# Two-layer hybrid of state-space scan, attention and feed-forward, prompt and samples

A Trainium2 kernel in Tile, and a series of changes to it. Each change is traced through the code, then its result is given.

The kernel runs two layers over 1024 prompt tokens and 32 sample tokens, held as eight [128, 1056] tiles and worked in three column blocks of 352. Weights arrive by DMA, are split into a high and a low F32R part, and `mm3` multiplies them with split activations into PSUM banks of tag `g`. Generators such as `steps`, `prep`, `ssd` and `stream` are queued in `Flow` and advanced one yield at a time between projection blocks, using the five banks of tag `p`. Each `ssd(j)` handles two heads: it builds the decay tiles, the chunk states `H` and the sums `py`, and updates `y`. Tiles share slots by tag, and the framework derives the waits between conflicting accesses from the recorded reads and writes.

## The inputs

The reference program's inputs, by name, type and shape:

~~~text
x_prompt: float32 [1, 1024, 1024]
x_sample: float32 [8, 4, 1024]
cache_win_k: float32 [2, 8, 128, 2, 64]
cache_win_v: float32 [2, 8, 128, 2, 64]
state_conv: float32 [2, 8, 3, 1536]
state_ssm: float32 [2, 8, 16, 64, 128]
norm_mix: float32 [2, 1024]
w_in: float32 [2, 1024, 3344]
q_norm: float32 [2, 64]
k_norm: float32 [2, 64]
sinks: float32 [2, 8]
conv_w: float32 [2, 4, 1536]
conv_b: float32 [2, 1536]
dt_bias: float32 [2, 16]
a_log: float32 [2, 16]
d_skip: float32 [2, 16]
ssm_norm: float32 [2, 1024]
w_out: float32 [2, 1536, 1024]
norm_ffn: float32 [2, 1024]
w_gate_up: float32 [2, 1024, 5632]
w_down: float32 [2, 2816, 1024]
~~~

## The kernel

This version passes the check below. Parts that the changes do not touch are left out, as marked.

~~~python
from collections import deque
from contextlib import ExitStack
import numpy as np
import concourse.bass as bass
import concourse.tile as tile
from concourse import mybir
from concourse._compat import with_exitstack
F32 = mybir.dt.float32
F32R = mybir.dt.float32r
I32 = mybir.dt.int32
AF = mybir.ActivationFunctionType
ALU = mybir.AluOpType
AX = mybir.AxisListType
P = 128
L = 2
D = 1024
S = 1024
NB = 8
NS = 32
T = S + NS
TW = 352
NT = 3
KD = 8
FF = 2816
EPS = 1e-6
THETA = 10000.0
PAST = 2048
NEG = -1e30
FBLOCKS = (5, 5, 4, 4, 4)
IN_ORDER = "d x10 x8 x0 x1 x2 z0 x3 z1 x11 z2 x9 x4 z3 x5 z4 x6 z5 x7 z6 v z7 k q0 q1 q2 q3".split()
LATE = [(0, 1), (1, 1), (2, 1), (3, 1), (4, 2), (6, 2)]
AHEAD = 1
WB = 5
BACC = dict(dynamic_dma_scratch_size=1024)
Q0, K0, V0, Z0, X0, DT0 = 0, 512, 640, 768, 1792, 3328
def _shape_constants():
# ... lines 37 to 61 left out
    pos = np.concatenate([np.arange(S), np.tile(PAST + np.arange(4), NB)]).astype(np.float32)
# ... lines 63 to 67 left out
CONST, COFF, COSSIN = _shape_constants()
class Flow:
    def __init__(self, tc):
        self.tc, self.anchor = tc, None
        self.queue, self.slow, self.soon, self.open = deque(), deque(), [], set()
        self.pace = 2
    def push(self, name, gen, after=0):
        self.open.add(name)
        if after:
            self.soon.append([after, lambda: self.queue.append((name, gen))])
        else:
            self.queue.append((name, gen))
    def later(self, f, after=1):
        self.soon.append([after, f])
    def push_slow(self, name, gen, pace=2):
        self.pace = pace
        self.open.add(name)
        self.slow.append((name, gen))
# ... lines 86 to 95 left out
    def tick(self, n=1):
        due = []
        for e in self.soon:
            e[0] -= 1
            if e[0] < 0:
                due.append(e)
        for e in due:
            self.soon.remove(e)
            e[1]()
        for _ in range(n + (len(self.queue) > 1)):
            self.step()
        if self.slow and self.anchor:
            with self.tc.issue_after(self.anchor.ins):
                for _ in range(self.pace):
                    self.step(self.slow)
    def need(self, *names):
        while any(n in self.open for n in names):
            self.tick()
    def drain(self):
        while self.queue or self.soon or self.slow:
            self.tick()
def tsl(t):
    return slice(t * TW, (t + 1) * TW)
def psl(t):
    return slice(t * TW, min((t + 1) * TW, S))
@with_exitstack
def body(ctx: ExitStack, tc, A, outs):
    nc = tc.nc
    (y_p, y_s, o_wkp, o_wvp, o_convp, o_ssmp, o_wks, o_wvs, o_convs, o_ssms) = outs
    V, SC, G, TE, SY = nc.vector, nc.scalar, nc.gpsimd, nc.tensor, nc.sync
    sb = ctx.enter_context(tc.tile_pool(name="sb", bufs=1))
    ps = ctx.enter_context(tc.tile_pool(name="ps", bufs=1, space=bass.MemoryType.PSUM))
    dr = ctx.enter_context(tc.tile_pool(name="dr", bufs=1, space=bass.MemoryType.DRAM))
    count = [0]
    def mk(tag, shape, dtype=F32, bufs=1):
        count[0] += 1
        return sb.tile(shape, dtype, tag=tag, name=f"{tag}_{count[0]}", bufs=bufs)
    def slot(tag, shape, dtype=F32):
        return mk(tag, shape, dtype, 2 if tag[0] == "F" else 1)
    def bank(tag, bufs):
        count[0] += 1
        return ps.tile([P, 512], F32, tag=tag, name=f"{tag}_{count[0]}", bufs=bufs)
    def gbank():
        return bank("g", 3)
    def pbank():
        return bank("p", 5)
    def bigs():
        return [mk("big", [P, T], bufs=8) for _ in range(8)]
    cst = sb.tile([P, CONST.shape[1]], F32, name="cst")
# ... lines 145 to 147 left out
    def C(n):
        o, w = COFF[n]
        return cst[:, o:o + w]
    ident, tri, blk, ones = C("ident"), C("tri"), C("blk"), C("ones")
    x = bigs()
    xr = []
    def load_x(b):
        r = slot(("A0", "A1", "A2", "A3", "A4", "A5", "F3", "F3", "F2")[b], [P, D])
        if b < 8:
            SY.dma_start(out=r, in_=A["x_prompt"][0, b * P:(b + 1) * P, :])
        else:
            SY.dma_start(out=r[0:NS], in_=A["x_sample"].rearrange("b t d -> (b t) d"))
        xr.append(r)
    for b in range(3):
        load_x(b)
    vc = sb.tile([P, 176], F32, name="vc")
    pt = pbank()
    TE.transpose(pt[:, 0:16], gmr, ident[0:16, 0:16])
    V.tensor_copy(vc[:, 0:16], pt[:, 0:16])
    def col(i):
        return vc[:, i:i + 1]
    def g_mix(l, k): return col(l * 8 + k)
    def g_ffn(l, k): return col(16 + l * 8 + k)
    def g_ssm(l, k): return col(32 + l * 8 + k)
    def c_b(l, m): return col(48 + l * 12 + m)
    def g_q(l): return col(72 + l)
    def g_k(l): return col(74 + l)
    def c_w(l, w, m): return col(80 + (l * 4 + w) * 12 + m)
    flow = Flow(tc)
    flip = [0]
    def split(hi, lo, src, eng=None):
        SC.copy(hi, src)
        if eng is None:
            flip[0] += 1
            eng = V if flip[0] % 2 else G
        eng.tensor_tensor(lo, src, hi.bitcast(F32), op=ALU.subtract)
    wlist, wready, load = deque(), {}, [None]
    def load_next():
        k, (fill, nk, cw) = wlist.popleft()
        raw = mk("w", [P, nk, cw], bufs=WB)
        load[0] = fill(raw)
        hi = mk("whi", [P, nk, cw], F32R, bufs=3)
        lo = mk("w", [P, nk, cw], F32R, bufs=WB)
        SC.copy(hi, raw)
        G.tensor_tensor(lo, raw, hi.bitcast(F32), op=ALU.subtract)
        wready[k] = hi, lo
    def weights(key):
        while wlist and (key not in wready or len(wready) <= AHEAD):
            load_next()
        return wready.pop(key)
    def w_cols(w, l, r0, nk, c0, cw):
        src = w[l, r0:r0 + nk * P, c0:c0 + cw].rearrange("(k p) m -> p k m", p=P)
        return lambda raw: SY.dma_start(out=raw, in_=src)
    def mm3(out, w, c0, cw, xs, nk, start=True, stop=True):
        hi, lo = w
        c = slice(c0, c0 + cw)
        for k in range(nk):
            xh, xl = xs(k)
            TE.matmul(out, lhsT=hi[:, k, c], rhs=xh, start=(start and k == 0), stop=False)
            TE.matmul(out, lhsT=hi[:, k, c], rhs=xl, start=False, stop=False)
            TE.matmul(out, lhsT=lo[:, k, c], rhs=xh, start=False, stop=(stop and k == nk - 1))
    def act_tiles():
        return ([mk("ahi", [P, KD, TW], F32R, 3) for _ in range(NT)],
                [mk("alo", [P, KD, TW], F32R, 3) for _ in range(NT)])
    def rsqrt(tag, src, n, bufs=2, scale=1.0, room=None):
        p, w = src.shape
        v, y, a = (room[0:p, i] for i in range(3)) if room is not None else (mk(tag + c, [P, w], bufs=bufs)[0:p] for c in "vya")
        V.tensor_scalar(v, src, 1.0 / n, EPS, op0=ALU.mult, op1=ALU.add)
        V.tensor_scalar(y.bitcast(I32), v.bitcast(I32), 1, None, op0=ALU.arith_shift_right)
        V.tensor_scalar(y.bitcast(I32), y.bitcast(I32), -1, 0x5f3759df, op0=ALU.mult, op1=ALU.add)
        for i in range(3):
            V.tensor_tensor(a, y, y, op=ALU.mult)
            V.scalar_tensor_tensor(a, a, -0.5, v, op0=ALU.mult, op1=ALU.mult)
            V.scalar_tensor_tensor(y, a, 1.5, y, op0=ALU.add, op1=ALU.mult)
        if scale != 1.0:
            V.tensor_scalar(y, y, scale, None, op0=ALU.mult)
        return y
    def rstd_of(sq, n):
        w = sq.shape[-1]
        q = w // 4
        pt = pbank()
        for c in range(4):
            TE.matmul(pt[0:q, 16 * c:16 * c + 1], lhsT=sq[:, c * q:(c + 1) * q], rhs=ones[:, 0:1], start=True, stop=True)
        return rsqrt("r4", pt[0:q, 0:64:16], n)
    def on_all(y):
        q = y.shape[0]
        pt = pbank()
        for c in range(4):
            TE.transpose(pt[:, c * q:(c + 1) * q], y[:, c:c + 1].to_broadcast([q, P]), ident[0:q, 0:q])
        return pt[:, 0:4 * q]
    def on_heads(y):
        q = TW // 4
        pt = pbank()
        for a in range(2):
            ye = mk("R", [q, 4, 64], bufs=3)
            V.tensor_copy(ye, y[:, 4 * a:4 * a + 4].unsqueeze(2).to_broadcast([q, 4, 64]))
            for c in range(2):
                TE.transpose(pt[:, (2 * a + c) * q:(2 * a + c + 1) * q], ye[:, 2 * c:2 * c + 2, :].rearrange("p h d -> p (h d)"), ident[0:q, 0:q])
        return pt[:, 0:TW]
    def norm_sq(k, src, acc):
        if k == 0:
            SC.activation(acc, src, AF.Square)
        else:
            sq = mk("nsq", [P, TW], bufs=2)
            SC.activation(sq, src, AF.Square)
            V.tensor_tensor(acc, acc, sq, op=ALU.add)
    def norm_end(x, gcol, u, t, root):
        r = on_all(root)
        for k in range(KD):
            s = mk("nu", [P, TW], bufs=3)
            V.scalar_tensor_tensor(s, x[k][:, tsl(t)], gcol(k), r, op0=ALU.mult, op1=ALU.mult)
            split(u[0][t][:, k, :], u[1][t][:, k, :], s, G if k % 4 else V)
    def accs():
        return [mk("R", [P, 380], bufs=3)[:, 0:TW] for _ in range(NT)]
    def halves(u):
        return lambda t: lambda k: (u[0][t][:, k, :], u[1][t][:, k, :])
    def rows(pairs):
        return lambda t: lambda k: (pairs[k][0][:, tsl(t)], pairs[k][1][:, tsl(t)])
    def accumulate(x, name, nk, xs, norm=None, after=None):
        def one(m, t, w, c0):
            pt = gbank()
            mm3(pt[:, 0:TW], w, c0, P, xs(t), nk)
            d = x[m][:, tsl(t)]
            flow.anchor = V.tensor_tensor(d, pt[:, 0:TW], d, op=ALU.add)
            if norm:
                norm_sq(m, d, norm[2][t])
            flow.tick()
# ... lines 275 to 288 left out
                    def root(t=t):
                        y = rstd_of(acc[t], D)
                        flow.later(lambda: norm_end(x, gcol, u, t, y))
# ... lines 292 to 294 left out
    def spill(x, dst):
        for k in range(KD):
            SY.dma_start(out=dst[k * P:(k + 1) * P, :], in_=x[k])
    xd = [dr.tile([D, T], F32, name=f"xd{l}") for l in range(L)]
    acd = [dr.tile([16, S], F32, name=f"acd{l}") for l in range(L)]
    cbd = [dr.tile([2, NS, P], F32, name=f"cbd{l}") for l in range(L)]
    for l in range(L):
        def win_cols(c0, cw=P, l=l):
            return w_cols(A["w_in"], l, 0, KD, c0, cw), KD, cw
        def q_cols(i, l=l):
            win = A["w_in"][l].rearrange("(k p) m -> p k m", p=P)
            def fill(raw):
                for g in range(2):
                    c0 = Q0 + g * 256 + i * 64
                    d = SY.dma_start(out=raw[:, :, g * 64:g * 64 + 64], in_=win[:, :, c0:c0 + 64])
                return d
            return fill, KD, P
        def attn_rows(m, n, l=l):
            def fill(raw):
                for g in range(2):
                    d = SY.dma_start(out=raw[64 * g:64 * g + 64],
                                 in_=A["w_out"][l, g * 256:g * 256 + 256, m * P:(m + n) * P].rearrange("(i p) m -> p i m", p=64))
                return d
            return fill, 4, n * P
# ... lines 319 to 343 left out
    s9 = sb.tile([P, 9], F32, name="s9")
    V.memset(s9, 0.0)
    rb = slot("F2", [P, T])
    for t in range(NT):
# ... lines 348 to 353 left out
        def rows_to_columns(src):
            pt = pbank()
            for i, m in enumerate(n):
                TE.transpose(pt[:, i * P:i * P + m], src(i)[0:m], ident[0:m, 0:m])
            return pt[:, 0:w]
        for k in range(KD):
            pt = rows_to_columns(lambda i: xr[3 * t + i][:, k * P:(k + 1) * P])
            (SC.copy if k % 2 and t else V.tensor_copy)(x[k][:, c0:c0 + w], pt)
        y = rsqrt("r3", s9[:, 3 * t:3 * t + 3], D, bufs=1)
        SC.copy(rb[:, c0:c0 + w], rows_to_columns(lambda i: y[:, i:i + 1].to_broadcast([P, P])))
        for k in range(KD):
            s = mk("nu", [P, TW], bufs=3)
            V.scalar_tensor_tensor(s, x[k][:, tsl(t)], g_mix(0, k), rb[:, tsl(t)], op0=ALU.mult, op1=ALU.mult)
            split(u[0][t][:, k, :], u[1][t][:, k, :], s, V if k % 4 == 3 else G)
    vrow = slot("F1", [P, P])
    wrow = slot("F1", [P, P])
# ... lines 370 to 372 left out
    SY.dma_start(out=vrow[32:56], in_=A["conv_b"].rearrange("l (k p) -> (l k) p", p=P))
    for hh in range(2):
        SY.dma_start(out=vrow[56:58, hh * 64:hh * 64 + 64], in_=A["q_norm"])
        SY.dma_start(out=vrow[58:60, hh * 64:hh * 64 + 64], in_=A["k_norm"])
    SY.dma_start(out=wrow[0:96], in_=A["conv_w"].rearrange("l w (m p) -> (l w m) p", p=P))
    pt = pbank()
    TE.transpose(pt[:, 0:60], vrow[0:60], ident[0:60, 0:60])
    TE.transpose(pt[:, 80:176], wrow[0:96], ident[0:96, 0:96])
    V.tensor_copy(vc[:, 16:76], pt[:, 0:60])
    V.tensor_copy(vc[:, 80:176], pt[:, 80:176])
    h16 = sb.tile([16, 8], F32, name="h16")
    with nc.allow_non_contiguous_dma(reason="a few small vectors"):
        SY.dma_start(out=h16[:, 0:2], in_=A["dt_bias"].rearrange("l h -> h l"))
        SY.dma_start(out=h16[:, 2:4], in_=A["a_log"].rearrange("l h -> h l"))
        SY.dma_start(out=h16[:, 4:6], in_=A["d_skip"].rearrange("l h -> h l"))
        SY.dma_start(out=h16[0:8, 6:8], in_=A["sinks"].rearrange("l h -> h l"))
    bc16 = sb.tile([P, 48], F32, name="bc16")
    SY.dma_start(out=bc16[:, 0:32], in_=A["a_log"].rearrange("l h -> (l h)").partition_broadcast(P))
    SY.dma_start(out=bc16[:, 32:48], in_=A["sinks"].rearrange("l h -> (l h)").partition_broadcast(P))
    SC.activation(h16[:, 2:4], h16[:, 2:4], AF.Exp)
    V.tensor_scalar(h16[:, 2:4], h16[:, 2:4], -1.0, None, op0=ALU.mult)
    SC.activation(bc16[:, 0:32], bc16[:, 0:32], AF.Exp)
    V.tensor_scalar(bc16, bc16, -1.0, None, op0=ALU.mult)
    def sel(j):
        t = mk("sel", [16, 2, 64], bufs=2)
        G.tensor_copy(t, ident[0:16, 2 * j:2 * j + 2].unsqueeze(2).to_broadcast([16, 2, 64]))
        return t.rearrange("p h d -> p (h d)")
    dcol = sb.tile([P, 8, 2], F32, name="dcol")
    skc = sb.tile([P, 2, 2], F32, name="skc")
    pt = pbank()
    selk = slot("F2", [8, 2, 8, 4, 4])
    for g in range(2):
        V.tensor_copy(selk[:, g].rearrange("p a i t -> p a (i t)"),
                      ident[0:8, 4 * g:4 * g + 4].unsqueeze(2).to_broadcast([8, 4, 4]).unsqueeze(1).to_broadcast([8, 8, 4, 4]))
    for j in range(8):
        TE.matmul(pt[:, 2 * j:2 * j + 2], lhsT=sel(j), rhs=h16[0:16, 4:6], start=True, stop=True)
    for g in range(2):
        TE.matmul(pt[:, 16 + 2 * g:18 + 2 * g], lhsT=selk[:, g].rearrange("p a i t -> p (a i t)"), rhs=h16[0:8, 6:8], start=True, stop=True)
    V.tensor_copy(dcol, pt[:, 0:16].rearrange("p (j l) -> p j l", j=8))
    V.tensor_scalar(skc, pt[:, 16:20].rearrange("p (j l) -> p j l", j=2), -1.0, None, op0=ALU.mult)
    spill(x, xd[0])
    for l in range(L):
        def proj(*parts):
            ws = [weights((l, p[0])) for p in parts]
            for t in range(NT):
                for w, p in zip(ws, parts):
                    pt = gbank()
                    mm3(pt[0:p[1], 0:TW], w, 0, p[1], halves(u)(t), KD)
                    p[2](t, pt)
                    flow.tick()
        dtT = slot("A4", [16, T])
        W = P + NS
        dt, acum, wdec, endx = mk("dt", [P, W]), mk("acum", [P, P]), mk("wdec", [P, P]), mk("endx", [P, P])
        sr = mk("sr", [16, 96 + P])
        def steps():
            t1, t2 = (mk("nsq", [P, 2, TW // 2], bufs=2) for _ in range(2))
            zx, s1, s2, s3 = (t[:, i, 0:W] for t in (t1, t2) for i in range(2))
            V.memset(zx[:, P:W], 0.0)
            pt = pbank()
            for c in range(8):
                TE.transpose(pt[:, c * 16:(c + 1) * 16], dtT[0:16, c * P:(c + 1) * P], ident[0:16, 0:16])
            V.tensor_copy(zx[:, 0:P].rearrange("p (h c) -> p h c", h=16), pt[:, 0:P].rearrange("p (c h) -> p h c", h=16))
            V.tensor_copy(zx[0:16, P:W], dtT[:, S:T])
            V.scalar_tensor_tensor(s1, zx, -1.0, zx, op0=ALU.mult, op1=ALU.min)
            SC.activation(s1, s1, AF.Exp)
            V.tensor_scalar(s2, s1, 2.0, None, op0=ALU.add)
            V.reciprocal(s2, s2)
            V.tensor_tensor(s1, s1, s2, op=ALU.mult)
            V.tensor_tensor(s2, s1, s1, op=ALU.mult)
            V.tensor_scalar(s3, s2, 1.0 / 17.0, None, op0=ALU.mult)
            for n in (15, 13, 11, 9, 7, 5, 3):
                V.scalar_tensor_tensor(s3, s3, 1.0 / n, s2, op0=ALU.add, op1=ALU.mult)
            V.scalar_tensor_tensor(s3, s3, 1.0, s1, op0=ALU.add, op1=ALU.mult)
            V.tensor_scalar(s1, zx, 0.0, None, op0=ALU.max)
            V.scalar_tensor_tensor(dt, s3, 2.0, s1, op0=ALU.mult, op1=ALU.add)
            dtA = s1[:, 0:P]
            V.tensor_tensor(dtA.rearrange("p (h c) -> p h c", h=16), dt[:, 0:P].rearrange("p (h c) -> p h c", h=16),
                            bc16[:, l * 16:l * 16 + 16].unsqueeze(2).to_broadcast([P, 16, 8]), op=ALU.mult)
            yield
            pt = pbank()
            TE.matmul(pt[:, 0:P], lhsT=tri, rhs=dtA, start=True, stop=True)
            TE.matmul(pt[:, P:2 * P], lhsT=ones, rhs=dtA, start=True, stop=True)
            V.tensor_copy(acum, pt[:, 0:P])
            V.tensor_tensor(wdec, pt[:, P:2 * P], acum, op=ALU.subtract)
            SC.activation(wdec, wdec, AF.Exp)
            V.tensor_tensor(wdec, wdec, dt[:, 0:P], op=ALU.mult)
            SC.activation(endx, pt[:, P:2 * P], AF.Exp)
            yield
            pt = pbank()
            TE.transpose(pt[:, 0:P], acum, ident)
            acT = s2[:, 0:P]
            V.tensor_copy(acT, pt[:, 0:P])
            SY.dma_start(out=acd[l].rearrange("h (c q) -> (h c) q", q=P), in_=acT)
            dts = dt[0:16, P:W]
            sac = mk("sac", [16, NB, 4])
            V.tensor_scalar(sac.rearrange("p b t -> p (b t)"), dts, h16[:, 2 + l:3 + l], None, op0=ALU.mult)
            for t in range(1, 4):
                V.tensor_tensor(sac[:, :, t:t + 1], sac[:, :, t:t + 1], sac[:, :, t - 1:t], op=ALU.add)
            V.tensor_copy(sr[:, 0:32], dts)
            V.tensor_tensor(sr[:, 32:64].rearrange("p (b t) -> p b t", t=4), sac[:, :, 3:4].to_broadcast([16, NB, 4]), sac, op=ALU.subtract)
            SC.activation(sr[:, 32:64], sr[:, 32:64], AF.Exp)
            V.tensor_tensor(sr[:, 32:64], sr[:, 32:64], dts, op=ALU.mult)
            SC.activation(sr[:, 64:96], sac.rearrange("p b t -> p (b t)"), AF.Exp)
            s4 = sr[:, 96:96 + P].rearrange("p (b q s) -> p b q s", b=NB, q=4)
            for q in range(4):
                V.tensor_tensor(s4[:, :, q, :], sac[:, :, q:q + 1].to_broadcast([16, NB, 4]), sac, op=ALU.subtract)
            V.tensor_scalar(sr[:, 96:], sr[:, 96:], 0.0, None, op0=ALU.min)
            SC.activation(sr[:, 96:], sr[:, 96:], AF.Exp)
            V.tensor_tensor(sr[:, 96:], sr[:, 96:], C("m4")[0:16], op=ALU.mult)
            yield
        cstT = mk("cstT", [P, 12, 24])
        pt = pbank()
        for i in range(2):
            csr = slot("F1", [24, 768])
            SY.dma_start(out=csr, in_=A["state_conv"][l, :, :, i * 768:i * 768 + 768].rearrange("b t c -> (b t) c"))
            for m in range(6):
                TE.transpose(pt[:, (i * 6 + m) * 24:(i * 6 + m + 1) * 24], csr[:, m * P:(m + 1) * P], ident[0:24, 0:24])
        V.tensor_copy(cstT.rearrange("p m c -> p (m c)"), pt[:, 0:288])
        rc = mk("rc", [P, 12, 27])
        def conv(m, dst):
            prev = [None]
            def evac(t, pt):
                n = min(TW, S - t * TW)
                R = mk("R", [P, 380], bufs=3)
                if t == 0:
                    G.memset(R[:, 0:3], 0.0)
                else:
                    V.tensor_copy(R[:, 0:3], prev[0][:, TW:TW + 3])
                prev[0] = R
                SC.copy(R[:, 3:3 + n], pt[:, 0:n])
                todo = [(dst[:, psl(t)], lambda w: R[:, w:w + n])]
                if n < TW:
                    Rs = R[:, 3 + n:59 + n].rearrange("p (b t) -> p b t", t=7)
                    V.tensor_copy(Rs[:, :, 0:3], cstT[:, m, :].rearrange("p (b t) -> p b t", t=3))
                    SC.copy(Rs[:, :, 3:7], pt[:, n:TW].rearrange("p (b t) -> p b t", t=4))
                    todo.append((dst[:, S:T].rearrange("p (b t) -> p b t", t=4), lambda w: Rs[:, :, w:w + 4]))
                    G.tensor_copy(rc[:, m, 0:3], R[:, n:n + 3])
                    G.tensor_copy(rc[:, m, 3:27].rearrange("p (b t) -> p b t", t=3), Rs[:, :, 4:7])
                for d, r in todo:
                    SC.activation(d, r(0), AF.Identity, bias=c_b(l, m), scale=c_w(l, 0, m))
                    for w in range(1, 4):
                        flow.anchor = V.scalar_tensor_tensor(d, r(w), c_w(l, w, m), d, op0=ALU.mult, op1=ALU.add)
                SC.activation(dst[:, tsl(t)], dst[:, tsl(t)], AF.Silu)
            return f"x{m}", P, evac
        def smalls(tag):
            return mk(tag, [P, 8, NS])
# ... lines 519 to 524 left out
        ys, groups = [], {}
        def prep(g, ct, bt):
            bk = slot("A1", [P, 8, P])
            cm = slot("A2", [P, 8, P])
            cbs = mk("cbs", [P, P])
            groups[g] = (ct, bk, cm, cbs)
            for h in range(2):
# ... lines 532 to 537 left out
                SC.copy(bk[:, h * 4:h * 4 + 4, :], pt.rearrange("p (c n) -> p c n", c=4))
                V.tensor_tensor(cm[:, h * 4:h * 4 + 4, :], p2.rearrange("p (c n) -> p c n", c=4),
                                tri.unsqueeze(1).to_broadcast([P, 4, P]), op=ALU.mult)
                yield
            pr = mk("nu", [P, NB, 4, 4], bufs=3)
            for b in range(NB):
                bs = slice(S + b * 4, S + b * 4 + 4)
                V.tensor_tensor(pr[:, b], ct[:, bs].unsqueeze(2).to_broadcast([P, 4, 4]),
                                bt[:, bs].unsqueeze(1).to_broadcast([P, 4, 4]), op=ALU.mult)
            pt = pbank()
            TE.transpose(pt[0:NS, 0:P], bt[:, S:T], ident)
            tok = mk("nu", [NS, P], bufs=3)
            V.tensor_copy(tok, pt[0:NS, 0:P])
            SY.dma_start(out=cbd[l][g], in_=tok)
            pt = pbank()
            TE.matmul(pt[:, 0:P], lhsT=ones, rhs=pr.rearrange("p b q s -> p (b q s)"), start=True, stop=True)
            V.tensor_copy(cbs, pt[:, 0:P])
            yield
        def ssd(j):
            g, y = j // 4, ys[j]
            ct, bk, cm, cbs = groups[g]
            H = slot("A4", [P, 8, P])
            bcs, tts, xds, pys = {}, {}, {}, {}
            for hf in range(2):
                sl = slice(hf * 512, hf * 512 + 512)
                bc = bcs[hf] = slot("F1", [P, 2, 512])
                SY.dma_start(out=bc, in_=acd[l][2 * j:2 * j + 2, sl].partition_broadcast(P))
                px = pbank()
                for c in range(4):
                    TE.transpose(px[:, c * P:(c + 1) * P], y[:, (hf * 4 + c) * P:(hf * 4 + c + 1) * P], ident)
                xd2 = xds[hf] = slot("F3", [P, 2, 4, 2, 64])
                for i, src in ((1, wdec), (0, dt)):
                    v = src[:, 2 * j * 8:2 * j * 8 + 16].rearrange("p (h c) -> p c h", h=2)[:, hf * 4:hf * 4 + 4, :]
                    V.tensor_tensor(xd2[:, i], px.rearrange("p (c h d) -> p c h d", c=4, h=2),
                                    v.unsqueeze(3).to_broadcast([P, 4, 2, 64]), op=ALU.mult)
                tt = tts[hf] = slot("F2", [P, 2, 512])
                for hh in range(2):
                    for c in range(4):
                        cc = (2 * j + hh) * 8 + hf * 4 + c
                        V.tensor_scalar(tt[:, hh, c * P:(c + 1) * P], bc[:, hh, c * P:(c + 1) * P],
                                        acum[:, cc:cc + 1], 0.0, op0=ALU.subtract, op1=ALU.min)
                SC.activation(tt, tt, AF.Exp)
                SC.activation(bc, bc, AF.Exp)
                G.tensor_tensor(bc, bc, ct[:, sl].unsqueeze(1).to_broadcast([P, 2, 512]), op=ALU.mult)
                V.tensor_tensor(tt, tt, cm[:, hf * 4:hf * 4 + 4, :].rearrange("p c q -> p (c q)").unsqueeze(1).to_broadcast([P, 2, 512]), op=ALU.mult)
                yield
            for hf in range(2):
                tt, xd2 = tts[hf], xds[hf]
                pS = pbank()
                for c in range(4):
                    TE.matmul(pS[:, c * P:(c + 1) * P], lhsT=bk[:, hf * 4 + c, :],
                              rhs=xd2[:, 1, c].rearrange("p h d -> p (h d)"), start=True, stop=True)
                for c in range(4):
                    ci = hf * 4 + c
                    if ci == 0:
                        V.tensor_copy(H[:, 0, :], pS[:, 0:P])
                    else:
                        for hh in range(2):
                            cc = (2 * j + hh) * 8 + ci
                            hs = slice(hh * 64, hh * 64 + 64)
                            V.scalar_tensor_tensor(H[:, ci, hs], H[:, ci - 1, hs], endx[:, cc:cc + 1],
                                                   pS[:, c * P + hh * 64:c * P + hh * 64 + 64], op0=ALU.mult, op1=ALU.add)
                py = pys[hf] = pbank()
                for c in range(4):
                    q = slice(c * P, (c + 1) * P)
                    for hh in range(2):
                        TE.matmul(py[hh * 64:hh * 64 + 64, q], lhsT=xd2[:, 0, c, hh, :], rhs=tt[:, hh, q],
                                  start=(c == 0), stop=False)
                yield
            for hf in range(2):
                sl = slice(hf * 512, hf * 512 + 512)
                py, bc = pys[hf], bcs[hf]
                for c in range(4):
                    ci = hf * 4 + c
                    q = slice(c * P, (c + 1) * P)
                    for hh in range(2):
                        if ci:
                            TE.matmul(py[hh * 64:hh * 64 + 64, q], lhsT=H[:, ci - 1, hh * 64:hh * 64 + 64], rhs=bc[:, hh, q],
                                      start=False, stop=(c == 3))
                V.scalar_tensor_tensor(y[:, sl], y[:, sl], dcol[:, j, l:l + 1], py, op0=ALU.mult, op1=ALU.add)
                if hf == 0:
                    yield
            pt = pbank()
            TE.transpose(pt[:, 0:P], H[:, 7, :], ident)
            ho = mk("ho", [P, P])
            SC.copy(ho, pt[:, 0:P])
            SY.dma_start(out=o_ssmp[l, 0, 2 * j:2 * j + 2].rearrange("h p n -> (h p) n"), in_=ho)
            yield
        def ssd_samples(j):
            G.tensor_copy(xss[:, j, :], ys[j][:, S:T])
            se = sel(j)
            yield
            cbs = groups[j // 4][3]
            pt = pbank()
            TE.matmul(pt[:, 0:96 + P], lhsT=se, rhs=sr, start=True, stop=True)
            V.tensor_tensor(xdts[:, j, :], xss[:, j, :], pt[:, 0:32], op=ALU.mult)
            V.tensor_tensor(xdds[:, j, :], xss[:, j, :], pt[:, 32:64], op=ALU.mult)
            V.tensor_copy(eacs[:, j, :], pt[:, 64:96])
            V.tensor_copy(eends[:, j, :], pt[:, 64:96].rearrange("p (b t) -> p b t", t=4)[:, :, 3])
            mb = mk("mb", [P, NB, 4, 4])
            V.tensor_tensor(mb.rearrange("p b q s -> p (b q s)"), pt[:, 96:96 + P], cbs, op=ALU.mult)
            V.tensor_tensor(mb, mb, xdts[:, j, :].rearrange("p (b s) -> p b s", s=4).unsqueeze(2).to_broadcast([P, NB, 4, 4]), op=ALU.mult)
            V.tensor_reduce(yit[:, j, :], mb.rearrange("p b q s -> p (b q) s"), axis=AX.X, op=ALU.add)
        def both(j):
            s = ssd_samples(j)
            for i, _ in enumerate(ssd(j)):
                if i < 2:
                    next(s, None)
                yield
        def hpn(states, g, b):
            return states[l, b, 8 * g:8 * g + 8].rearrange("(j h) p n -> (h p) j n", h=2)
        def stream(g):
            ct = groups[g][0]
            def fetch(b):
                sc = mk("sc", [P, 2, 4, P])
                SY.dma_start(out=sc[:, 0], in_=hpn(A["state_ssm"], g, b))
                return sc
            for b in range(NB):
                sc = fetch(b)
                for _ in range(3):
                    yield
                pt = pbank()
                for jj in range(4):
                    TE.transpose(pt[:, jj * P:(jj + 1) * P], sc[:, 0, jj, :], ident)
                SC.copy(sc[:, 1], pt.rearrange("p (j m) -> p j m", j=4))
                yield
                pt = pbank()
                for jj in range(4):
                    TE.matmul(pt[:, jj * 4:jj * 4 + 4], lhsT=sc[:, 1, jj, :], rhs=ct[:, S + b * 4:S + b * 4 + 4], start=True, stop=True)
                V.tensor_copy(yiv[:, 4 * g:4 * g + 4, b, :], pt[:, 0:16].rearrange("p (j t) -> p j t", j=4))
                yield
        gaccs = {}
        def zgate(j):
            if j % 4 == 0:
                gaccs[j // 4] = slot("A3", [P, T])
            y, gacc = ys[j], gaccs[j // 4]
            def evac(t, pt):
                n = min(TW, S - t * TW)
                sz = mk("nu", [P, TW], bufs=3)
                SC.activation(sz[:, 0:n], pt[:, 0:n], AF.Silu)
                if n < TW:
                    SC.activation(zs[:, j, :], pt[:, n:TW], AF.Silu)
                ysl, ga = y[:, psl(t)], gacc[:, psl(t)]
                flow.anchor = V.tensor_tensor(ysl, ysl, sz[:, 0:n], op=ALU.mult)
                if j % 4 == 0:
                    SC.activation(ga, ysl, AF.Square)
                else:
                    SC.activation(sz[:, 0:n], ysl, AF.Square)
                    G.tensor_tensor(ga, ga, sz[:, 0:n], op=ALU.add)
            return f"z{j}", P, evac
        def gnorm(g):
            pt = pbank()
            for c in range(8):
                TE.matmul(pt[:, 16 * c:16 * c + 1], lhsT=gaccs[g][:, c * P:(c + 1) * P], rhs=ones[:, 0:1], start=True, stop=True)
            y = rsqrt("rk", pt[:, 0:P:16], 512)
            yield
            yield
            for h in range(2):
                r = pbank()
                for c in range(4):
                    TE.transpose(r[:, c * P:(c + 1) * P], y[:, 4 * h + c:4 * h + c + 1].to_broadcast([P, P]), ident)
                sl = slice(h * 512, h * 512 + 512)
                for j in range(4 * g, 4 * g + 4):
                    V.scalar_tensor_tensor(ys[j][:, sl], ys[j][:, sl], g_ssm(l, j), r, op0=ALU.mult, op1=ALU.mult)
                yield
        def xs(j):
            ys.append(mk("big", [P, T], bufs=8))
            proj(conv(j, ys[j]))
            flow.push(f"ssd{j}", both(j))
        def z(j):
            flow.need(f"ssd{j}")
            proj(zgate(j))
        ct = slot("A0", [P, T])
        bt = mk("big", [P, T], bufs=8)
        proj(("d", 16, lambda t, pt: V.tensor_scalar(dtT[:, tsl(t)], pt[0:16, 0:TW], h16[:, l:l + 1], None, op0=ALU.add)),
             conv(10, ct))
        flow.push("steps", steps())
        proj(conv(8, bt))
        flow.push("prep0", prep(0, ct, bt))
        xs(0)
        xs(1)
        flow.push_slow("str0", stream(0))
        with tc.issue_after(load[0].ins):
            SY.dma_start(out=o_wks[l, :, 0:124], in_=A["cache_win_k"][l, :, 4:128])
            SY.dma_start(out=o_wvs[l, :, 0:124], in_=A["cache_win_v"][l, :, 4:128])
        xs(2)
        z(0)
        xs(3)
        z(1)
        ct = slot("A5", [P, T])
        bt = mk("big", [P, T], bufs=8)
        proj(conv(11, ct))
        z(2)
        proj(conv(9, bt))
        flow.need("ssd3")
        flow.push("prep1", prep(1, ct, bt))
        xs(4)
        z(3)
        flow.push("gn0", gnorm(0))
        flow.push_slow("str1", stream(1))
        xs(5)
        z(4)
        xs(6)
        z(5)
        xs(7)
        z(6)
        vT = slot("A0", [P, T])
        proj(("v", P, lambda t, pt: SC.copy(vT[:, tsl(t)], pt[:, 0:TW])))
        z(7)
        flow.push("gn1", gnorm(1))
        vtok = slot("A1", [P, 8, P])
        vsm = mk("vsm", [NS, P])
        def vtoks():
            for h in range(2):
                pt = pbank()
                for c in range(4):
                    TE.transpose(pt[:, c * P:(c + 1) * P], vT[:, (h * 4 + c) * P:(h * 4 + c + 1) * P], ident)
                SC.copy(vtok[:, h * 4:h * 4 + 4, :], pt.rearrange("p (c n) -> p c n", c=4))
            pt = pbank()
            TE.transpose(pt[0:NS, 0:P], vT[:, S:T], ident)
            V.tensor_copy(vsm, pt[0:NS, 0:P])
# ... lines 759 to 765 left out
        def rope(d, t):
            rot = mk("nu", [P, TW], bufs=3)
            for b in range(4):
                s = b ^ 1
                SC.copy(rot[b * 32:b * 32 + 32], d[s * 32:s * 32 + 32])
            V.tensor_tensor(d, d, cos[:, tsl(t)], op=ALU.mult)
            G.tensor_tensor(rot, rot, sin[:, tsl(t)], op=ALU.mult)
            V.tensor_tensor(d, d, rot, op=ALU.add)
# ... lines 774 to 779 left out
            def rest():
                q = TW // 4
                if not ksum:
                    ksum.append(pbank())
                for c in range(4):
                    o = 8 * t + 2 * c
                    TE.matmul(ksum[0][0:q, o:o + 2], lhsT=sq[:, c * q:(c + 1) * q], rhs=blk[:, 0:P:64], start=True, stop=True)
                if t == 2:
                    flow.push("kn", knorm(rsqrt("r8", ksum[0][0:q, 0:24], 64)))
            flow.later(rest, 0)
        def knorm(y):
            yield
            for t in range(NT):
                d = kT[:, tsl(t)]
                V.scalar_tensor_tensor(d, d, g_k(l), on_heads(y[:, 8 * t:8 * t + 8]), op0=ALU.mult, op1=ALU.mult)
                rope(d, t)
                yield
# ... lines 797 to 818 left out
        def qnorm():
            y = rsqrt("rq", pq[0][:, 0:64 + 4 * NS], 64, room=slot("F2", [P, 3, 64 + 4 * NS]))
            V.tensor_scalar(rq.rearrange("p i n g -> p (i n g)"), y[:, 0:64], -0.125, None, op0=ALU.mult)
            for i in range(4):
                ds = qT[i][:, S:T]
                V.tensor_tensor(ds, ds, y[:, 64 + NS * i:64 + NS * i + NS], op=ALU.mult)
# ... lines 825 to 862 left out
        def mixed(t, pt):
            q3[2](t, pt)
            for j in range(8):
                split(mix[0][t][:, j, :], mix[1][t][:, j, :], ys[j][:, tsl(t)])
# ... lines 867 to 870 left out
        sinkb = bc16[:, 32 + l * 8:40 + l * 8]
        def score(s, ps, keep, scale, sink, m):
            V.tensor_tensor_reduce(s, ps, keep, scale, sink, ALU.add, ALU.min, m)
        def softmax(s, m, sc):
            n, w = s.shape[1:3]
            den = mk("sd", [P, 4], bufs=2)
            for i in range(n):
                SC.activation(s[:, i], s[:, i], AF.Exp, bias=m[:, i:i + 1], scale=-1.0, accum_out=den[:, i:i + 1])
            V.reciprocal(den, den)
            for i in range(n):
                sc.tensor_scalar(s[:, i, 0:w - 1], s[:, i, 0:w - 1], den[:, i:i + 1], None, op0=ALU.mult)
        S_, PT_ = {}, {}
        kring = mk("xs3", [P, 3, 2, P], F32R)
        klow = (kring[:, 2], mk("nu", [P, 2, P], F32R, bufs=3))
        def places(n):
            return ((n - n % 2, n - 1 + n % 2) if n else (0,))
# ... lines 887 to 920 left out
        def transp(n):
            for g in range(2):
                s = S_.pop((n, g))
                pT = PT_[n, g] = slot("F3", [P, 2, 4, P])
                for h in range(len(places(n))):
                    pt = pbank()
                    for i in range(4):
                        TE.transpose(pt[:, i * P:(i + 1) * P], s[:, i, h * P:(h + 1) * P], ident)
                    (V.tensor_copy if g else SC.copy)(pT[:, h], pt.rearrange("p (i q) -> p i q", i=4))
        def pv(n):
            po = pbank()
            blocks = places(n)
            for h, kb in enumerate(blocks):
                for g in range(2):
                    TE.matmul(po[64 * g:64 * g + 64, :], lhsT=vtok[:, kb, 64 * g:64 * g + 64],
                              rhs=PT_[n, g][:, h].rearrange("p i q -> p (i q)"), start=(h == 0), stop=(h == len(blocks) - 1))
            for i in range(4):
                (V.tensor_copy if i % 2 else SC.copy)(qT[i][:, n * P:(n + 1) * P], po[:, i * P:(i + 1) * P])
# ... lines 939 to 1026 left out
        def one_ssm(m, w):
            for t in range(NT):
                pt = gbank()
                mm3(pt[:, 0:TW], w, 0, P, halves(mix)(t), 8)
                d = x[m][:, tsl(t)]
                V.tensor_tensor(d, pt[:, 0:TW], d, op=ALU.add)
                flow.tick(2 if (m * 3 + t) % 4 == 3 else 1)
# ... lines 1034 to 1047 left out
        def root(t):
            roots[t] = rstd_of(acc[t], D)
        for m in range(8):
            w = weights((l, "attn", m))
            for t in range(NT):
# ... lines 1053 to 1067 left out
                flow.tick()
        def hpair(f, hh, hl, swap):
            ws = [weights((l, "gu", part, f)) for part in range(2)]
            sg = {}
# ... lines 1072 to 1111 left out
        def out_halves(h, blocks):
            for b in blocks:
                out_half(b, h)
                yield
        def out_blocks(t):
            if t is None:
                flow.push("oa", out_halves(0, range(9)))
            else:
                flow.push(f"o{t}", out_halves(1, ((0, 1), (2, 3, 4), (5, 6, 7, 8))[t]), after=1)
# ... lines 1121 to 1143 left out
_INS = ["x_prompt", "x_sample", "cache_win_k", "cache_win_v", "state_conv", "state_ssm", "norm_mix", "w_in", "q_norm",
        "k_norm", "sinks", "conv_w", "conv_b", "dt_bias", "a_log", "d_skip", "ssm_norm", "w_out", "norm_ffn",
        "w_gate_up", "w_down"]
_OUTS = [(1, S, D), (NB, 4, D), (L, 1, 128, 2, 64), (L, 1, 128, 2, 64), (L, 1, 3, 1536), (L, 1, 16, 64, 128),
         (L, NB, 128, 2, 64), (L, NB, 128, 2, 64), (L, NB, 3, 1536), (L, NB, 16, 64, 128)]
def build(nc, shapes):
    A = {n: nc.dram_tensor(f"in_{n}_dram", s, F32, kind="ExternalInput").ap() for n, s in shapes.items()}
    outs = [nc.dram_tensor(f"out_{i}_dram", s, F32, kind="ExternalOutput").ap() for i, s in enumerate(_OUTS)]
    with tile.TileContext(nc, schedule_with_timeline_sim=True) as tc:
        body(tc, A, outs)
def kernel(**inputs):
    import concourse.bacc as bacc
    from concourse.bass_utils import run_bass_kernel_spmd
    nc = bacc.Bacc("TRN2", target_bir_lowering=False, num_devices=1, **BACC)
    host = {n: np.ascontiguousarray(inputs[n]) for n in _INS}
    host["const"], host["cs"] = CONST, COSSIN
    build(nc, {n: a.shape for n, a in host.items()})
    r = run_bass_kernel_spmd(nc, [{f"in_{n}_dram": a for n, a in host.items()}], core_ids=[0])
    return tuple(r.results[0][f"out_{i}_dram"] for i in range(len(_OUTS)))
~~~

## The check

Each version is built for the chip and then run in the instruction-level simulator with its race detector on. The run must end, and the outputs must be finite and agree with the reference within bounds. A version can fail by a data race (a PSUM bank conflict among them), a semaphore race, a deadlock, NaN or inf, wrong values, a read of memory that it has not written, or a refusal by the build. The simulator fills memory that was never written with NaN and refuses most reads of bytes that still belong to an earlier tile. Tile gives a tile its slot at its first write; tiles of one tag take their slots in the order in which the code first writes them, while other ready work may be reordered; a deadlock over slots is found when the kernel is built.

## Change 1, to the kernel above

~~~diff
--- before.py
+++ after.py
@@ -574,15 +574,15 @@
                 for hh in range(2):
                     for c in range(4):
                         cc = (2 * j + hh) * 8 + hf * 4 + c
-                        V.tensor_scalar(tt[:, hh, c * P:(c + 1) * P], bc[:, hh, c * P:(c + 1) * P],
-                                        acum[:, cc:cc + 1], 0.0, op0=ALU.subtract, op1=ALU.min)
-                SC.activation(tt, tt, AF.Exp)
+                        SC.activation(tt[:, hh, c * P:(c + 1) * P], bc[:, hh, c * P:(c + 1) * P], AF.Exp, bias=acum[:, cc:cc + 1])
                 SC.activation(bc, bc, AF.Exp)
                 G.tensor_tensor(bc, bc, ct[:, sl].unsqueeze(1).to_broadcast([P, 2, 512]), op=ALU.mult)
-                V.tensor_tensor(tt, tt, cm[:, hf * 4:hf * 4 + 4, :].rearrange("p c q -> p (c q)").unsqueeze(1).to_broadcast([P, 2, 512]), op=ALU.mult)
+                for hh in range(2):
+                    V.scalar_tensor_tensor(tt[:, hh], tt[:, hh], 1.0, cm[:, hf * 4:hf * 4 + 4, :].rearrange("p c q -> p (c q)"),
+                                           op0=ALU.min, op1=ALU.mult)
                 yield
             for hf in range(2):
-                tt, xd2 = tts[hf], xds[hf]
+                xd2 = xds[hf]
                 pS = pbank()
                 for c in range(4):
                     TE.matmul(pS[:, c * P:(c + 1) * P], lhsT=bk[:, hf * 4 + c, :],
@@ -597,13 +597,16 @@
                             hs = slice(hh * 64, hh * 64 + 64)
                             V.scalar_tensor_tensor(H[:, ci, hs], H[:, ci - 1, hs], endx[:, cc:cc + 1],
                                                    pS[:, c * P + hh * 64:c * P + hh * 64 + 64], op0=ALU.mult, op1=ALU.add)
+            yield
+            for hf in range(2):
+                tt, xd2 = tts[hf], xds[hf]
                 py = pys[hf] = pbank()
                 for c in range(4):
                     q = slice(c * P, (c + 1) * P)
                     for hh in range(2):
                         TE.matmul(py[hh * 64:hh * 64 + 64, q], lhsT=xd2[:, 0, c, hh, :], rhs=tt[:, hh, q],
                                   start=(c == 0), stop=False)
-                yield
+            yield
             for hf in range(2):
                 sl = slice(hf * 512, hf * 512 + 512)
                 py, bc = pys[hf], bcs[hf]
@@ -615,8 +618,6 @@
                             TE.matmul(py[hh * 64:hh * 64 + 64, q], lhsT=H[:, ci - 1, hh * 64:hh * 64 + 64], rhs=bc[:, hh, q],
                                       start=False, stop=(c == 3))
                 V.scalar_tensor_tensor(y[:, sl], y[:, sl], dcol[:, j, l:l + 1], py, op0=ALU.mult, op1=ALU.add)
-                if hf == 0:
-                    yield
             pt = pbank()
             TE.transpose(pt[:, 0:P], H[:, 7, :], ident)
             ho = mk("ho", [P, P])
@@ -648,24 +649,33 @@
             return states[l, b, 8 * g:8 * g + 8].rearrange("(j h) p n -> (h p) j n", h=2)
         def stream(g):
             ct = groups[g][0]
-            def fetch(b):
-                sc = mk("sc", [P, 2, 4, P])
-                SY.dma_start(out=sc[:, 0], in_=hpn(A["state_ssm"], g, b))
-                return sc
-            for b in range(NB):
-                sc = fetch(b)
-                for _ in range(3):
+            for q in range(2):
+                for jp in range(2):
+                    sc = mk("sc", [P, 4, 2, P])
+                    j0 = 8 * g + 4 * jp
+                    for b in range(4):
+                        SY.dma_start(out=sc[:, b], in_=A["state_ssm"][l, 4 * q + b, j0:j0 + 4].rearrange("(j h) p n -> (h p) j n", h=2))
+                    for _ in range(3):
+                        yield
+                    for h in range(2):
+                        pt = pbank()
+                        for i in range(4):
+                            TE.transpose(pt[:, i * P:(i + 1) * P], sc[:, 2 * h + i // 2, i % 2, :], ident)
+                        SC.copy(sc[:, 2 * h:2 * h + 2], pt.rearrange("p (b j m) -> p b j m", b=2, j=2))
+                        yield
+                    pt = pbank()
+                    for b in range(4):
+                        TE.matmul(pt[32 * b:32 * b + 32, 0:2 * P], lhsT=ct[:, S:T], rhs=sc[:, b].rearrange("p j m -> p (j m)"),
+                                  start=True, stop=True, tile_position=(0, 32 * b))
+                    y4 = mk("nsq", [P, 2, P], bufs=2)
+                    SC.copy(y4.rearrange("p j m -> p (j m)"), pt[:, 0:2 * P])
                     yield
-                pt = pbank()
-                for jj in range(4):
-                    TE.transpose(pt[:, jj * P:(jj + 1) * P], sc[:, 0, jj, :], ident)
-                SC.copy(sc[:, 1], pt.rearrange("p (j m) -> p j m", j=4))
-                yield
-                pt = pbank()
-                for jj in range(4):
-                    TE.matmul(pt[:, jj * 4:jj * 4 + 4], lhsT=sc[:, 1, jj, :], rhs=ct[:, S + b * 4:S + b * 4 + 4], start=True, stop=True)
-                V.tensor_copy(yiv[:, 4 * g:4 * g + 4, b, :], pt[:, 0:16].rearrange("p (j t) -> p j t", j=4))
-                yield
+                    pt = pbank()
+                    for j in range(2):
+                        TE.transpose(pt[:, j * 256:j * 256 + P], y4[:, j, :], ident)
+                    own = pt.rearrange("p (j c) -> p j c", j=2)[:, :, 16 * q:16 * q + 144].rearrange("p j (b x) -> p j b x", x=36)
+                    V.tensor_copy(yiv[:, 4 * g + 2 * jp:4 * g + 2 * jp + 2, 4 * q:4 * q + 4, :], own[:, :, :, 0:4])
+                    yield
         gaccs = {}
         def zgate(j):
             if j % 4 == 0:
~~~

This change computes the decay tile `tt` in `ssd` by a biased Exp clamped at 1, regroups `ssd`'s matmuls and yields, and has `stream` handle four samples at a time. Two things are to be checked: whether Exp of `bc` with bias `acum` gives the same decay as the clamped difference it replaces, and whether `own` picks each sample's own four columns for `yiv`.

In `steps`, `dtA` is `dt` times columns of `bc16` that hold -1.0 times the Exp of `a_log`. `dt` is a softplus and so positive, which makes `acum`, the `tri` sum of `dtA`, negative. `bc` holds the same sums laid along the query position. The replaced lines took `bc` minus `acum` before Exp. An ACTIVATE computes func(scale * in + bias), as the Trainium skill states in "ScalarE: Activation LUTs". `V.tensor_copy(acum, pt[:, 0:P])` keeps the plain sign, so `AF.Exp, bias=acum[:, cc:cc + 1]` yields exp(bc + acum). At equal positions with a sum of -3 the factor should be exp(0) = 1, and it is exp(-6), about 0.0025. The clamp `op0=ALU.min` with 1.0 never acts, because both terms are negative.

`own` starts block b at column 16q + 36b = 32b + 4(4q + b), which is sample 4q + b in row group b, and the last column copied is 127. That place holds.

The shrunken `tt` enters `py` and through it columns 0 to 1023 of every `y`, so the prompt's values are wrong.

Verdict: it gives wrong values.

Result: the version gave wrong values.

~~~text
output 0 (1, 1024, 1024): relative error 6.499e-01 (under 2e-2 is asked for); farthest at (0, 451, 972): 5.500581741333008 for -41.50403594970703
output 1 (8, 4, 1024): relative error 2.964e-05 (under 2e-2 is asked for); farthest at (5, 2, 939): -0.3477787971496582 for -0.350391149520874
output 2 (2, 1, 128, 2, 64): relative error 3.690e-01 (under 2e-2 is asked for); farthest at (1, 0, 37, 0, 11): -1.0039187669754028 for 1.64773428440094
output 3 (2, 1, 128, 2, 64): relative error 3.557e-01 (under 2e-2 is asked for); farthest at (1, 0, 76, 1, 59): -2.6980485916137695 for -0.1967371106147766
output 4 (2, 1, 3, 1536): relative error 4.131e-01 (under 2e-2 is asked for); farthest at (1, 0, 0, 1360): -3.0708799362182617 for -0.4722777009010315
[cut]
~~~

## Change 2, to the kernel above

~~~diff
--- before.py
+++ after.py
@@ -574,15 +574,14 @@
                 for hh in range(2):
                     for c in range(4):
                         cc = (2 * j + hh) * 8 + hf * 4 + c
-                        V.tensor_scalar(tt[:, hh, c * P:(c + 1) * P], bc[:, hh, c * P:(c + 1) * P],
-                                        acum[:, cc:cc + 1], 0.0, op0=ALU.subtract, op1=ALU.min)
-                SC.activation(tt, tt, AF.Exp)
+                        SC.activation(tt[:, hh, c * P:(c + 1) * P], bc[:, hh, c * P:(c + 1) * P], AF.Relu, bias=acum[:, cc:cc + 1], scale=-1.0)
+                SC.activation(tt, tt, AF.Exp, scale=-1.0)
                 SC.activation(bc, bc, AF.Exp)
                 G.tensor_tensor(bc, bc, ct[:, sl].unsqueeze(1).to_broadcast([P, 2, 512]), op=ALU.mult)
                 V.tensor_tensor(tt, tt, cm[:, hf * 4:hf * 4 + 4, :].rearrange("p c q -> p (c q)").unsqueeze(1).to_broadcast([P, 2, 512]), op=ALU.mult)
                 yield
             for hf in range(2):
-                tt, xd2 = tts[hf], xds[hf]
+                xd2 = xds[hf]
                 pS = pbank()
                 for c in range(4):
                     TE.matmul(pS[:, c * P:(c + 1) * P], lhsT=bk[:, hf * 4 + c, :],
@@ -597,13 +596,16 @@
                             hs = slice(hh * 64, hh * 64 + 64)
                             V.scalar_tensor_tensor(H[:, ci, hs], H[:, ci - 1, hs], endx[:, cc:cc + 1],
                                                    pS[:, c * P + hh * 64:c * P + hh * 64 + 64], op0=ALU.mult, op1=ALU.add)
+            yield
+            for hf in range(2):
+                tt, xd2 = tts[hf], xds[hf]
                 py = pys[hf] = pbank()
                 for c in range(4):
                     q = slice(c * P, (c + 1) * P)
                     for hh in range(2):
                         TE.matmul(py[hh * 64:hh * 64 + 64, q], lhsT=xd2[:, 0, c, hh, :], rhs=tt[:, hh, q],
                                   start=(c == 0), stop=False)
-                yield
+            yield
             for hf in range(2):
                 sl = slice(hf * 512, hf * 512 + 512)
                 py, bc = pys[hf], bcs[hf]
@@ -615,8 +617,6 @@
                             TE.matmul(py[hh * 64:hh * 64 + 64, q], lhsT=H[:, ci - 1, hh * 64:hh * 64 + 64], rhs=bc[:, hh, q],
                                       start=False, stop=(c == 3))
                 V.scalar_tensor_tensor(y[:, sl], y[:, sl], dcol[:, j, l:l + 1], py, op0=ALU.mult, op1=ALU.add)
-                if hf == 0:
-                    yield
             pt = pbank()
             TE.transpose(pt[:, 0:P], H[:, 7, :], ident)
             ho = mk("ho", [P, P])
@@ -648,24 +648,33 @@
             return states[l, b, 8 * g:8 * g + 8].rearrange("(j h) p n -> (h p) j n", h=2)
         def stream(g):
             ct = groups[g][0]
-            def fetch(b):
-                sc = mk("sc", [P, 2, 4, P])
-                SY.dma_start(out=sc[:, 0], in_=hpn(A["state_ssm"], g, b))
-                return sc
-            for b in range(NB):
-                sc = fetch(b)
-                for _ in range(3):
+            for q in range(2):
+                for jp in range(2):
+                    sc = mk("sc", [P, 4, 2, P])
+                    j0 = 8 * g + 4 * jp
+                    for b in range(4):
+                        SY.dma_start(out=sc[:, b], in_=A["state_ssm"][l, 4 * q + b, j0:j0 + 4].rearrange("(j h) p n -> (h p) j n", h=2))
+                    for _ in range(3):
+                        yield
+                    for h in range(2):
+                        pt = pbank()
+                        for i in range(4):
+                            TE.transpose(pt[:, i * P:(i + 1) * P], sc[:, 2 * h + i // 2, i % 2, :], ident)
+                        SC.copy(sc[:, 2 * h:2 * h + 2], pt.rearrange("p (b j m) -> p b j m", b=2, j=2))
+                        yield
+                    pt = pbank()
+                    for b in range(4):
+                        TE.matmul(pt[32 * b:32 * b + 32, 0:2 * P], lhsT=ct[:, S:T], rhs=sc[:, b].rearrange("p j m -> p (j m)"),
+                                  start=True, stop=True, tile_position=(0, 32 * b))
+                    y4 = mk("nsq", [P, 2, P], bufs=2)
+                    SC.copy(y4.rearrange("p j m -> p (j m)"), pt[:, 0:2 * P])
                     yield
-                pt = pbank()
-                for jj in range(4):
-                    TE.transpose(pt[:, jj * P:(jj + 1) * P], sc[:, 0, jj, :], ident)
-                SC.copy(sc[:, 1], pt.rearrange("p (j m) -> p j m", j=4))
-                yield
-                pt = pbank()
-                for jj in range(4):
-                    TE.matmul(pt[:, jj * 4:jj * 4 + 4], lhsT=sc[:, 1, jj, :], rhs=ct[:, S + b * 4:S + b * 4 + 4], start=True, stop=True)
-                V.tensor_copy(yiv[:, 4 * g:4 * g + 4, b, :], pt[:, 0:16].rearrange("p (j t) -> p j t", j=4))
-                yield
+                    pt = pbank()
+                    for j in range(2):
+                        TE.transpose(pt[:, j * 256:j * 256 + P], y4[:, j, :], ident)
+                    own = pt.rearrange("p (j c) -> p j c", j=2)[:, :, 16 * q:16 * q + 144].rearrange("p j (b x) -> p j b x", x=36)
+                    V.tensor_copy(yiv[:, 4 * g + 2 * jp:4 * g + 2 * jp + 2, 4 * q:4 * q + 4, :], own[:, :, :, 0:4])
+                    yield
         gaccs = {}
         def zgate(j):
             if j % 4 == 0:
~~~

This change computes the decay tile `tt` in `ssd` by Relu and Exp on the Scalar engine, regroups `ssd`'s matmuls and yields, and has `stream` handle four samples at a time. Two things are to be checked: whether the two activations give the exponential of `bc` minus `acum` clamped at zero, and whether `own` picks only written columns, each sample's own, for `yiv`.

Relu is applied to `bc` with `scale=-1.0` and `bias=acum[:, cc:cc + 1]`, which leaves max(acum - bc, 0) in `tt`. `SC.activation(tt, tt, AF.Exp, scale=-1.0)` turns that into exp(min(bc - acum, 0)). The 2 × 4 Relu calls fill all 2 × 512 columns of `tt`. `SC.activation(bc, bc, AF.Exp)` is traced behind those eight readers, so its write is ordered after them and the clamped difference is formed from the raw sums.

Matmul b writes rows 32b to 32b + 31 of `pt`, one row per sample token. The Trainium skill, "PSUM — Partial Sum Buffer", limits a `first_mm` clear to the bank's written quadrants, so the four `start=True` matmuls leave each other alone. The transposes move row r of `y4` to column j*256 + r, with r below 128. Sample 4q + b owns tokens from 16q + 4b, hence columns from 32b + 16q + 4b = 16q + 36b. A block of 36 starting at 16q lands there, and `0:4` keeps its four tokens. The largest column is 16 + 108 + 3 = 127, short of the unwritten 128 to 255.

Verdict: it passes the check.

Result: the version passed the check.

## Change 3, on top of change 2

~~~diff
--- before.py
+++ after.py
@@ -574,8 +574,9 @@
                 for hh in range(2):
                     for c in range(4):
                         cc = (2 * j + hh) * 8 + hf * 4 + c
-                        SC.activation(tt[:, hh, c * P:(c + 1) * P], bc[:, hh, c * P:(c + 1) * P], AF.Relu, bias=acum[:, cc:cc + 1], scale=-1.0)
-                SC.activation(tt, tt, AF.Exp, scale=-1.0)
+                        V.tensor_scalar(tt[:, hh, c * P:(c + 1) * P], bc[:, hh, c * P:(c + 1) * P],
+                                        acum[:, cc:cc + 1], 0.0, op0=ALU.subtract, op1=ALU.min)
+                SC.activation(tt, tt, AF.Exp)
                 SC.activation(bc, bc, AF.Exp)
                 G.tensor_tensor(bc, bc, ct[:, sl].unsqueeze(1).to_broadcast([P, 2, 512]), op=ALU.mult)
                 V.tensor_tensor(tt, tt, cm[:, hf * 4:hf * 4 + 4, :].rearrange("p c q -> p (c q)").unsqueeze(1).to_broadcast([P, 2, 512]), op=ALU.mult)
~~~

This change moves the clamped difference for `tt` in `ssd` from Relu activations back to `V.tensor_scalar` and drops the negative scale from the Exp after it. Two things are to be checked: whether `tt` holds the same exponent, with the same sign, when Exp reads it, and whether every `V.tensor_scalar` read of `bc` comes before the Exp that overwrites `bc` in place.

`V.tensor_scalar` applies `op0=ALU.subtract` with `acum[:, cc:cc + 1]` and then `op1=ALU.min` with 0.0, so `tt` holds min(bc - acum, 0). In the version it starts from, `tt` held max(acum - bc, 0), the same number with the other sign, and Exp carried `scale=-1.0`. Both signs turn together: `SC.activation(tt, tt, AF.Exp)` has no scale and reads an exponent of zero or less. The index `cc` still picks head and chunk, at most 15 * 8 + 7 = 127 of the 128 columns of `acum`.

For each `hf`, 2 × 4 = 8 calls on the Vector engine read `bc` in slices of 128 and cover its 2 × 512 columns. `SC.activation(bc, bc, AF.Exp)` is traced after all eight and overwrites the whole tile from the Scalar engine. Each call is a recorded reader of `bc`, so that write waits for the completion of all eight. The Exp on `tt` waits in the same way for the eight writes it reads. The second half has its own `bc`, since `slot` gives `F1` two slots, and the first half's Exp does not reach it.

Verdict: it passes the check.

Result: the version passed the check.

## Change 4, on top of change 2

~~~diff
--- before.py
+++ after.py
@@ -605,7 +605,7 @@
                     for hh in range(2):
                         TE.matmul(py[hh * 64:hh * 64 + 64, q], lhsT=xd2[:, 0, c, hh, :], rhs=tt[:, hh, q],
                                   start=(c == 0), stop=False)
-            yield
+                yield
             for hf in range(2):
                 sl = slice(hf * 512, hf * 512 + 512)
                 py, bc = pys[hf], bcs[hf]
~~~

This change moves a yield of `ssd` into the loop that fills `py`, so that other queued work can be traced between its two halves. Two things are to be checked: whether the five `p` banks suffice for that work while `pys` holds banks open, and whether `tts[1]` and `xds[1]` keep their `F2` and `F3` slots until the second half's matmuls read them.

At the moved `yield`, `ssd` holds `pys[0]`, one of the five banks of tag `p`. Before it reads `pys[0]` it asks for one more bank, `pys[1]`. `stream`, traced in between, takes one `pbank()` at a time and copies it out before its next `yield`, as in `SC.copy(y4.rearrange("p j m -> p (j m)"), pt[:, 0:2 * P])`. Those copies do not wait on `py`, so their banks return and `pys[1]` receives one. From then on two banks are held, as at the `yield` of the version it starts from, and three circulate until the third loop reads both, so the five suffice.

`slot` gives `F2` and `F3` two slots each, and `tts[0]`, `tts[1]`, `xds[0]` and `xds[1]` fill them. A slot is released only when every accessor of its tile has finished. For `tts[1]` and `xds[1]` these accessors include the second half's eight matmuls, wherever the `yield` stands. Those matmuls read tiles written before the `yield` and need only `pys[1]` besides. They therefore wait on no later `F2` or `F3` tile, and such a tile, if it takes the slot of `tts[1]` or `xds[1]`, waits for them.

Verdict: it passes the check.

Result: the version passed the check.

## Change 5, on top of change 2

~~~diff
--- before.py
+++ after.py
@@ -617,6 +617,8 @@
                             TE.matmul(py[hh * 64:hh * 64 + 64, q], lhsT=H[:, ci - 1, hh * 64:hh * 64 + 64], rhs=bc[:, hh, q],
                                       start=False, stop=(c == 3))
                 V.scalar_tensor_tensor(y[:, sl], y[:, sl], dcol[:, j, l:l + 1], py, op0=ALU.mult, op1=ALU.add)
+                if hf == 0:
+                    yield
             pt = pbank()
             TE.transpose(pt[:, 0:P], H[:, 7, :], ident)
             ho = mk("ho", [P, P])
~~~

This change adds a yield to `ssd` after the first half of `y` is updated, so that other queued work can be traced before the second half. Two things are to be checked: whether `pys[1]` can stay open across the extra yield without starving other users of the `p` banks, and whether no other step reads the second half of `y` before it is updated.

When the new `yield` is reached, the update of `y` for `hf` 0 has been traced as the last reader of `pys[0]`, so that bank goes back. `pys[1]` alone stays open, one of five, and four circulate. `stream`, traced at the `yield`, copies each bank out before its own next `yield`. What `pys[1]` still awaits is eight matmuls on `H[:, 3]` to `H[:, 6]` and `bcs[1]`, all written earlier, and then the second update. None of these asks for a new bank, so no circle of waits can form.

The second half of `y` is columns 512 to 1023. `ssd_samples` is advanced by `both` at `i` 0 and 1, while the new `yield` is `i` 4, and of `y` it reads only `ys[j][:, S:T]`, columns 1024 to 1055. The `px` transposes belong to the first loop and want the old values. `zgate` reads the half, but `z(j)` first calls `flow.need(f"ssd{j}")`, which ticks while the name of that generator is open. The second update is thus traced before `zgate` reads it, and the recorded dependency orders the two.

Verdict: it passes the check.

Result: the version passed the check.
